# A change to a kernel

A Trainium2 kernel in Tile for eight cores. Each change is traced through the code before it is run; then its result is given, and at the end why.

## The inputs

From the reference program:

~~~python
D_MODEL = 1024
BATCH = 1
SEQ = 2048
DEPTH = 2
DEC_BATCH = 1
DEC_SEQ = 512
PAST_LEN = 128
GLA_HEADS = 4
GLA_DK = 128
GLA_DV = 128
GLA_KW = GLA_HEADS * GLA_DK
GLA_WIDTH = GLA_HEADS * GLA_DV
GLA_RANK = 16
GLA_TAU = 16.0
GLA_CHUNK = 64
SWA_HEADS = 8
SWA_KV_HEADS = 2
SWA_GROUP = SWA_HEADS // SWA_KV_HEADS
SWA_HD = 64
SWA_WIDTH = SWA_HEADS * SWA_HD
SWA_KVW = SWA_KV_HEADS * SWA_HD
WINDOW = 128
BLOCK = 128
REL_BUCKETS = 32
REL_MAX_DIST = 128
CONV_WIDTH = D_MODEL
CONV_K = 3
DN_ALPHA = (2 * DEPTH) ** 0.25
DN_BETA = (8 * DEPTH) ** -0.25
LN_EPS = 1e-5
NORM_EPS = 1e-6
N_EVEN = (DEPTH + 1) // 2
N_ODD = DEPTH // 2
EVEN_SPLITS = (GLA_KW, GLA_KW, GLA_WIDTH, GLA_WIDTH, 2 * GLA_RANK, SWA_WIDTH, SWA_KVW, SWA_KVW, SWA_WIDTH)
EVEN_IN = sum(EVEN_SPLITS)
EVEN_MIX = GLA_WIDTH + SWA_WIDTH
ODD_IN = 4 * CONV_WIDTH
kernel_name = "hybrid_gla_swa_shortconv_encoder"
_drawn_inputs = setup_float32
def setup_float32(seed: int = 0) -> dict:
    key = jax.random.key(0)
    ks = jax.random.split(key, 20)
    nrm = lambda k, shape, s: jax.random.normal(k, shape, jnp.float32) * s
    return {
        "x_prompt": nrm(ks[0], (BATCH, SEQ, D_MODEL), 1.0),
        "x_sample": nrm(ks[1], (DEC_BATCH, DEC_SEQ, D_MODEL), 1.0),
        "w_in_even": nrm(ks[2], (N_EVEN, D_MODEL, EVEN_IN), D_MODEL ** -0.5),
        "gla_w_up_fwd": nrm(ks[3], (N_EVEN, GLA_RANK, GLA_KW), GLA_RANK ** -0.5),
        "gla_b_fwd": nrm(ks[4], (N_EVEN, GLA_KW), 0.01),
        "gla_w_up_bwd": nrm(ks[5], (N_EVEN, GLA_RANK, GLA_KW), GLA_RANK ** -0.5),
        "gla_b_bwd": nrm(ks[6], (N_EVEN, GLA_KW), 0.01),
        "gla_norm_g": 1.0 + nrm(ks[7], (N_EVEN, GLA_DV), 0.01),
        "swa_sink": nrm(ks[8], (N_EVEN, SWA_HEADS), 0.5),
        "rel_bias": nrm(ks[9], (REL_BUCKETS, SWA_HEADS), 0.5),
        "w_out_even": nrm(ks[10], (N_EVEN, EVEN_MIX, D_MODEL), EVEN_MIX ** -0.5 * DN_BETA),
        "w_in_odd": nrm(ks[11], (N_ODD, D_MODEL, ODD_IN), D_MODEL ** -0.5),
        "conv_w": nrm(ks[12], (N_ODD, CONV_K, CONV_WIDTH), CONV_K ** -0.5),
        "w_out_odd": nrm(ks[13], (N_ODD, CONV_WIDTH, D_MODEL), CONV_WIDTH ** -0.5 * DN_BETA),
        "ln_g": 1.0 + nrm(ks[14], (DEPTH, D_MODEL), 0.01),
        "ln_b": nrm(ks[15], (DEPTH, D_MODEL), 0.01),
    }
def setup_float32(seed=0):
    import zlib
    import numpy as np
    out = dict(_drawn_inputs(seed))
    spreads = {}
    factors = {'gla_w_up_fwd': 4.976,
     'gla_b_fwd': 26.457,
     'gla_w_up_bwd': 4.897,
     'gla_b_bwd': 24.829,
     'gla_norm_g': 27.114,
     'swa_sink': 64.0,
     'rel_bias': 7.166,
     'ln_g': 3.842,
     'ln_b': 3.696}
    for name, (base, spread) in spreads.items():
        noise = np.random.default_rng([zlib.crc32(name.encode()), seed]).standard_normal(out[name].shape)
        drawn = base * np.exp(spread * noise) if base else spread * noise
        out[name] = jnp.asarray(drawn.astype(out[name].dtype))
    for name, factor in factors.items():
        out[name] = (out[name] * factor).astype(out[name].dtype)
    return out
def setup_inputs():
    return {k: jnp.asarray(v).astype(jnp.bfloat16) for k, v in setup_float32(0).items()}
~~~

## The kernel

This version passes the check below. Parts that the changes do not touch are left out, as marked.

~~~python
import math
import numpy as np
from concourse import bass, mybir
from concourse.libnrt import (
    PhysicalAddress,
    get_dma_mask_from_physical,
    logical_to_physical_core_id,
)
from concourse.kernels.custom_comms.operand import DstId, remote_transfer
BF = mybir.dt.bfloat16
F32 = mybir.dt.float32
AF = mybir.ActivationFunctionType
ALU = mybir.AluOpType
AX = mybir.AxisListType
POOL = mybir.EngineType.Pool
SP = mybir.EngineType.SP
NEG = -30000.0
SILU_SET = "silu_and_others"
RT2 = math.sqrt(2.0)
def input_shard_spec():
    return {"x_prompt": (None, "core_a", None), "x_sample": (None, "core_a", None)}
def _np_bf16():
    import ml_dtypes
    return ml_dtypes.bfloat16
def _bucket_onehot():
    m = np.arange(512)
# ... lines 27 to 35 left out
    for i in range(512):
        if n[i] <= 128:
            oh[bucket[i], i] = 1.0
        else:
            oh[32, i] = 1.0
    return oh
def _const_bf():
    p = np.arange(128)
    ident = np.eye(128)
    flip = np.eye(128)[::-1]
    t, i = p[:, None], p[None, :]
    mf = np.where((t > 63) & (t <= i), 1.0, 0.0) - np.where((t > i) & (t <= 63), 1.0, 0.0)
    mb = np.where((t >= i) & (t < 64), 1.0, 0.0) - np.where((t >= 64) & (t < i), 1.0, 0.0)
    hv = np.stack([p < 64, p >= 64], 1).astype(np.float64)
    ones = np.full((128, 128), 1.0 / 128)
    return np.concatenate(
        [ident, flip, -mf / 16, -mb / 16, -hv / 16, ones, _bucket_onehot()], 1
    ).astype(np.float32)
C_ID, C_FL, C_MF, C_MB, C_HV, C_ON, C_OH = 0, 128, 256, 384, 512, 514, 642
C_END = 642 + 512
def kernel(tc, ins, outs):
    nc = tc.nc
    bfnp = _np_bf16()
    cst_d = nc.inline_tensor(_const_bf().astype(bfnp), name="cst_tab")
    msk = np.where(np.arange(128)[:, None] > np.arange(128)[None, :], 1, 0)
    msk_d = nc.inline_tensor(np.tile(msk, (1, 4)).astype(np.uint8), name="mask_tab")
    pen = np.zeros((8, 2), np.float32)
# ... lines 63 to 65 left out
    tdram = nc.dram_tensor("tdram", [2, 512], BF)
    ph = {}
    def core_id(arm, r):
        key = (arm.node_id_4 & 1, arm.logical - arm.logical % 8 + r)
        if key not in ph:
            ph[key] = logical_to_physical_core_id(key[1], key[0], trn_type="TRN2")
        return ph[key]
    def sends(arm, cc, items):
        me = arm.pa.phys
        order = sorted(range(len(items)), key=lambda k: bin(get_dma_mask_from_physical(me, core_id(arm, items[k][0]))).count("1"))
        taken, out = 0, [None] * len(items)
        for k in order:
            r, src, dst, sem, n = items[k]
            pd = core_id(arm, r)
            free = get_dma_mask_from_physical(me, pd) & ~taken
# ... lines 81 to 85 left out
            out[k] = remote_transfer(
# ... lines 87 to 89 left out
                src=src,
                dst=dst,
            )
        cc.remote_dma_fused(out)
    from contextlib import ExitStack
    top = ExitStack()
    with top:
        cpool = top.enter_context(tc.sbuf_pool(name="consts", bufs=1))
        psA = top.enter_context(tc.psum_pool(name="psA", bufs=4))
        psT = top.enter_context(tc.psum_pool(name="psT", bufs=2))
        psS = top.enter_context(tc.psum_pool(name="psS", bufs=2))
        pid = nc.sync.partition_id()
        hh = pid % 4
        cst = cpool.tile([128, C_END], BF, name="cst")
        ident = cst[:, C_ID : C_ID + 128]
        mask = cpool.tile([128, 512], mybir.dt.uint8, name="mask")
        pent = cpool.tile([128, 2], F32, name="pent")
        wo = cpool.tile([128, 8, 1024], BF, name="wo")
        wi1 = cpool.tile([128, 4, 8, 512], BF, name="wi1")
        lnT = cpool.tile([128, 2, 8], BF, name="lnT")
        lnTf = cpool.tile([128, 2, 8], F32, name="lnTf")
        cw = cpool.tile([128, 3, 8], BF, name="cw")
        cwf = cpool.tile([128, 3, 8], F32, name="cwf")
        RY = cpool.tile([128, 8, 320], BF, name="RY")
        RF = cpool.tile([128, 2, 128], BF, name="RF")
        RG = cpool.tile([128, 2, 128], BF, name="RG")
        RH = cpool.tile([64, 2, 128], BF, name="RH")
        RV = cpool.tile([128, 2, 64], BF, name="RV")
        xo = cpool.tile([128, 3, 1024], BF, name="xo")
        xT1 = cpool.tile([128, 8, 324], BF, name="xT1")
        x1 = xo
        RE = cpool.tile([128, 2, 16], BF, name="RE")
        RJ = cpool.tile([128, 16], BF, name="RJ")
        epst = cpool.tile([128, 1], F32, name="epst")
        nc.gpsimd.memset(epst[:], 1e-6)
        lnsc = cpool.tile([128, 1], F32, name="lnsc")
        nc.gpsimd.memset(lnsc[:], math.log(128.0 ** -0.5))
        mhalf = cpool.tile([128, 1], F32, name="mhalf")
# ... lines 128 to 130 left out
        def after(inst, names):
            for nm in names:
                tc.add_manual_dep(
                    inst.ins, nm,
                    mybir.DependencyInfo(mybir.DependencyClass.NoSync, mybir.DependencyReason.DATA),
                    reason="activation table order",
                )
        def evac(out, in_, scale=None, eng=None):
            if eng is None:
                acts["n"] += 1
                eng = "a" if acts["n"] % 2 else "v"
            if eng == "a":
                if scale is None:
                    nc.scalar.activation(out, in_, AF.Copy)
                else:
                    nc.scalar.activation(out, in_, AF.Copy, scale=scale)
            else:
                if scale is None:
                    nc.vector.tensor_copy(out, in_)
                else:
                    nc.vector.tensor_scalar_mul(out, in_, scale)
        l0 = ExitStack()
        bpool = l0.enter_context(tc.sbuf_pool(name="attn", bufs=1))
        wk = l0.enter_context(tc.sbuf_pool(name="work", bufs=3))
        pa_ = ExitStack()
        apool = pa_.enter_context(tc.sbuf_pool(name="proj", bufs=1, side="right"))
        xp_ = ExitStack()
        xpool = xp_.enter_context(tc.sbuf_pool(name="xtok", bufs=8))
        wA = apool.tile([128, 8, 6, 128], BF, name="wA")
        wV = apool.tile([128, 8, 192], BF, name="wV")
        wup = bpool.tile([128, 256], BF, name="wup")
        rb = bpool.tile([128, 2], BF, name="rb")
        snk = bpool.tile([128, 2], BF, name="snk")
        snf = bpool.tile([128, 2], F32, name="snf")
        ng = bpool.tile([128, 1], BF, name="ng")
        ngf = bpool.tile([128, 1], F32, name="ngf")
        W = ins["w_in_even"][0]
        def wcols(off, n):
            return W[:, bass.ds(off, n)].rearrange("(k p) c -> p k c", p=128)
        XP, XS = ins["x_prompt"][0], ins["x_sample"][0]
        xg = [xpool.tile([128, 1024], BF, name="xg") for _ in range(10)]
        nc.gpsimd.memset(wA[:, :, 0, 96:128], 0.0)
        nc.gpsimd.memset(wup[:], 0.0)
        nc.gpsimd.memset(rb[:], 0.0)
        nc.gpsimd.memset(rb[32:64, :], NEG)
        def xload(t, e):
            src = XP[128 * t : 128 * t + 128, :] if t < 8 else XS[128 * (t - 8) : 128 * (t - 8) + 128, :]
            e.dma_start(out=xg[t][:], in_=src)
# ... lines 179 to 191 left out
        WI = ins["w_in_odd"][0].rearrange("(k p) (b f c) -> f b p k c", p=128, b=4, c=512)
        ldma.close()
        pid_g = nc.gpsimd.partition_id()
        hg = pid_g % 4
        q_ = nc.gpsimd
        q_.dma_start(out=rb[0:32, :], in_=ins["rel_bias"][:, bass.ds(hg * 2, 2)])
        q_.dma_start(out=wup[64:80, 0:128], in_=ins["gla_w_up_fwd"][0][:, bass.ds(hg * 128, 128)])
        q_.dma_start(out=wup[80:96, 128:256], in_=ins["gla_w_up_bwd"][0][:, bass.ds(hg * 128, 128)])
        q_.dma_start(out=wup[96:97, 0:128], in_=ins["gla_b_fwd"][:, bass.ds(hg * 128, 128)])
        q_.dma_start(out=wup[96:97, 128:256], in_=ins["gla_b_bwd"][:, bass.ds(hg * 128, 128)])
        q_.dma_start(out=snk[:], in_=ins["swa_sink"][0, bass.ds(hg * 2, 2)].partition_broadcast(128))
        q_.dma_start(out=pent[:], in_=pen_d[bass.ds(pid_g, 1), :].flatten().partition_broadcast(128))
        q_.dma_start(out=ng[:], in_=ins["gla_norm_g"][0].rearrange("(p o) -> p o", o=1))
        q_.dma_start(out=mask[:], in_=msk_d[:])
        nc.gpsimd.tensor_scalar(snf[:], snk[:], -1.0, None, ALU.mult)
        nc.gpsimd.tensor_scalar(ngf[:], ng[:], 0.5, None, ALU.mult)
        brev = bpool.tile([128, 2, 384], BF, name="brev")
        bias = bpool.tile([128, 2, 3, 384], BF, name="bias")
        def make_bias1():
            T2 = bpool.tile([2, 512], BF, name="T2")
            pt = psS.tile([128, 512], F32, name="sm", tag="sm")
            nc.tensor.matmul(pt[0:2, :], lhsT=rb[:, :], rhs=cst[:, C_OH : C_OH + 512], start=True, stop=True)
            nc.vector.tensor_scalar_mul(T2[:], pt[0:2, :], -1.0)
            nc.sync.dma_start(out=tdram[:], in_=T2[:])
            nc.sync.dma_start(out=wA[:, :, 5, :], in_=wcols(hh * 128 + 2848, 128))
            for a in range(2):
                nc.sync.dma_start(out=brev[:, a, :], in_=bass.AP(tdram, a * 512, [[1, 128], [1, 384]]))
            nc.sync.dma_start(out=wA[:, :, 2, :], in_=wcols(hh * 128, 128))
            nc.sync.dma_start(out=wA[:, :, 3, :], in_=wcols(hh * 128 + 512, 128))
            nc.sync.dma_start(out=wA[:, :, 4, :], in_=wcols(hh * 128 + 1536, 128))
        def make_bias2():
            for a in range(2):
                pb = psS.tile([128, 512], F32, name="sm", tag="sm")
                nc.tensor.matmul(pb[:, 0:384], lhsT=cst[:, C_FL : C_FL + 128], rhs=brev[:, a, :], start=True, stop=True)
                evac(bias[:, a, 0, :], pb[:, 0:384], eng="a" if a else "v")
                nc.gpsimd.tensor_scalar(bias[:, a, 1, 0:128], bias[:, a, 0, 0:128], pent[:, 0:1], None, ALU.add)
                nc.gpsimd.tensor_copy(bias[:, a, 1, 128:384], bias[:, a, 0, 128:384])
            for a in range(2):
                nc.gpsimd.tensor_copy(bias[:, a, 2, 0:256], bias[:, a, 0, 0:256])
                nc.gpsimd.tensor_scalar(bias[:, a, 2, 256:384], bias[:, a, 0, 256:384], pent[:, 1:2], None, ALU.add)
        xT = apool.tile([128, 8, 1280], BF, name="xT")
        kgd = bpool.tile([128, 14, 128], BF, name="kgd")
        sq = [bpool.tile([128, 1280], BF, name=f"sq{a}") for a in range(2)]
        sqf = bpool.tile([128, 1280], BF, name="sqf")
        vG = bpool.tile([128, 10, 128], BF, name="vG")
        vS = bpool.tile([128, 12, 192], BF, name="vS")
        zG = bpool.tile([128, 1280], BF, name="zG")
        zS = bpool.tile([128, 1280], BF, name="zS")
# ... lines 240 to 250 left out
        def proj(w, g, n):
            p = psA.tile([128, 512], F32, name="mm", tag="mm")
            for k in range(8):
                nc.tensor.matmul(
                    p[:, 0:n], lhsT=wA[:, k, w, :], rhs=xT[:, k, g * 512 : g * 512 + n],
                    start=(k == 0), stop=(k == 7),
                )
            return p
        spl = bpool.tile([128, 10, 256], BF, name="spl")
        chunk_k = [1, 2, 3, 4, 5, 6, 7, 8, 11, 12]
        lact = ExitStack()
        lact.enter_context(tc.manual_schedule(engines={mybir.EngineType.Activation, mybir.EngineType.PE, SP}))
        def xtr(t):
            if t % 2:
                tp = psS.tile([128, 1024], BF, name="tpx", tag="sm")
            else:
                tp = psT.tile([128, 1024], BF, name="tp", tag="tp")
            for k in range(8):
                nc.tensor.transpose(tp[:, k * 128 : k * 128 + 128], xg[t][:, k * 128 : k * 128 + 128], ident)
            tpv = tp[:].rearrange("p (k c) -> p k c", k=8)
            evac(xT[:, 0:4, t * 128 : t * 128 + 128], tpv[:, 0:4, :], eng="v")
            evac(xT[:, 4:8, t * 128 : t * 128 + 128], tpv[:, 4:8, :], eng="a")
        def kgd_proj(g):
            p = proj(0, g, 512 if g < 2 else 256)
            if g < 2:
                c0 = 1 + 4 * g
                evac(kgd[0:96, c0 : c0 + 4, :], p[0:96, :].rearrange("p (c t) -> p c t", t=128), eng="v")
            else:
                evac(kgd[0:96, 11:13, :], p[0:96, 0:256].rearrange("p (c t) -> p c t", t=128), eng="v")
        gn = (512, 512, 256)
        def z_proj(w, zt, g):
            n = gn[g]
            p = proj(w, g, n)
            ez = wk2.tile([128, 512], F32, name="ez", bufs=1)
            exps.append(nc.scalar.activation(ez[:, 0:n], p[:, 0:n], AF.Tanh, scale=0.5).ins.name)
            nc.vector.scalar_tensor_tensor(
                out=zt[:, g * 512 : g * 512 + n], in0=ez[:, 0:n], scalar=1.0, in1=p[:, 0:n],
                op0=ALU.add, op1=ALU.mult,
            )
        hs = bpool.tile([128, 10, 4], F32, name="hs")
        X = bpool.tile([128, 2, 12], F32, name="X")
        XD = bpool.tile([128, 2, 12], F32, name="XD")
        XW = bpool.tile([128, 2, 12], F32, name="XW")
        def chunk_decays():
            hs_p = psS.tile([128, 512], F32, name="sm", tag="sm")
            for c in range(10):
                for d in range(2):
                    o = c * 4 + d * 2
                    nc.tensor.matmul(
                        hs_p[:, o : o + 2], lhsT=spl[:, c, d * 128 : d * 128 + 128], rhs=cst[:, C_HV : C_HV + 2],
                        start=True, stop=True,
                    )
            nc.vector.tensor_copy(hs[:], hs_p[:, 0:40].rearrange("p (c x) -> p c x", x=4))
            for c0, n, e0 in ((0, 8, 0), (8, 2, 9)):
                for d in range(2):
                    lo, hi = 2 * d, 2 * d + 1
                    nc.gpsimd.tensor_copy(X[:, d, e0 : e0 + 1], hs[:, c0, lo : lo + 1])
                    nc.gpsimd.tensor_add(X[:, d, e0 + 1 : e0 + n], hs[:, c0 : c0 + n - 1, hi], hs[:, c0 + 1 : c0 + n, lo])
                    nc.gpsimd.tensor_copy(X[:, d, e0 + n : e0 + n + 1], hs[:, c0 + n - 1, hi : hi + 1])
            exps.append(nc.scalar.activation(XD[:], X[:], AF.Exp).ins.name)
        def prefix_decays():
            for c0, n, e0 in ((0, 8, 0), (8, 2, 9)):
                nc.gpsimd.tensor_copy(XW[:, 0, e0 : e0 + 1], XD[:, 0, e0 : e0 + 1])
                for e in range(e0 + 1, e0 + n):
                    nc.gpsimd.tensor_mul(XW[:, 0, e : e + 1], XW[:, 0, e - 1 : e], XD[:, 0, e : e + 1])
                nc.gpsimd.tensor_copy(XW[:, 1, e0 + n : e0 + n + 1], XD[:, 1, e0 + n : e0 + n + 1])
                for e in range(e0 + n - 1, e0, -1):
                    nc.gpsimd.tensor_mul(XW[:, 1, e : e + 1], XW[:, 1, e + 1 : e + 2], XD[:, 1, e : e + 1])
        wz = bpool.tile([128, 512], BF, name="wz")
        nc.vector.memset(wz[:], 0.0)
        pw = psA.tile([128, 512], F32, name="mm", tag="mm")
        for _ in range(6):
            nc.tensor.matmul(pw[:], lhsT=wz[:, 0:128], rhs=wz[:], start=True, stop=True)
        for t in range(4):
            xtr(t)
        kgd_proj(0)
        def gates(c2):
            p = psA.tile([128, 512], F32, name="mm", tag="mm")
            for j in range(2):
                nc.tensor.matmul(
                    p[:, j * 256 : j * 256 + 256], lhsT=kgd[:, chunk_k[2 * c2 + j], :], rhs=wup[:],
                    start=True, stop=True,
                )
            nc.scalar.activation(
                spl[:, 2 * c2 : 2 * c2 + 2, :], p[:].rearrange("p (c d) -> p c d", c=2), AF.Softplus, scale=-1.0
            )
        for t in range(4, 8):
            xtr(t)
# ... lines 339 to 347 left out
        for g in range(3):
            n = gn[g]
            o = g * 512
            p = proj(1, g, n)
            evac(sq[0][0:64, o : o + n], p[0:64, 0:n], scale=-0.125, eng="v")
            evac(sqf[64:128, o : o + n], p[64:128, 0:n], scale=-0.125, eng="a")
            nc.sync.dma_start(out=sq[1][0:64, o : o + n], in_=sqf[64:128, o : o + n])
            if g == 0:
# ... lines 356 to 373 left out
        def v_proj(ti):
            p = psA.tile([128, 512], F32, name="mm", tag="mm")
            for k in range(8):
                nc.tensor.matmul(
                    p[:, 0:192], lhsT=xT[:, k, ti * 128 : ti * 128 + 128], rhs=wV[:, k, :],
                    start=(k == 0), stop=(k == 7),
                )
            evac(vG[:, ti, :], p[:, 0:128], eng="a")
            evac(vS[:, ti, 64:128], p[:, 128:192], eng="v")
        xp_.close()
        lr = ExitStack()
        dpool = lr.enter_context(tc.sbuf_pool(name="late", bufs=1, reuse_waits="tile"))
        wk2 = lr.enter_context(tc.sbuf_pool(name="work2", bufs=2, reuse_waits="tile"))
        SF = dpool.tile([128, 2, 128], BF, name="SF")
        SG = dpool.tile([128, 2, 128], BF, name="SG")
        YG = bpool.tile([128, 4, 320], BF, name="YG")
        YS = bpool.tile([128, 4, 320], BF, name="YS")
        qd = [bpool.tile([128, 1280], BF, name=f"qd{d}") for d in range(2)]
        kd = [bpool.tile([128, 1280], BF, name=f"kd{d}") for d in range(2)]
        Sx = [bpool.tile([128, 385], F32, name=f"Sx{i}") for i in range(4)]
# ... lines 394 to 396 left out
        BO = (1, 2, 3, 4, 5, 6, 0, 7, 8, 9)
        def swa_a(u):
# ... lines 399 to 404 left out
            pS = psA.tile([128, 512], F32, name="mm", tag="mm")
            nc.tensor.matmul(
                pS[:, 0:384], lhsT=sq[a][:, b * 128 : b * 128 + 128],
                rhs=kgd[:, kc : kc + 3, :].rearrange("p c t -> p (c t)"), start=True, stop=True,
            )
            S = Sx[u % 4]
            mx = wk.tile([128, 1], F32, name="mx")
            nc.vector.tensor_tensor_reduce(
                out=S[:, 0:384], in0=pS[:, 0:384], in1=bias[:, a, var, :], scale=1.0,
                scalar=snf[:, a : a + 1], op0=ALU.add, op1=ALU.min, accum_out=mx[:],
            )
            swa_st[u] = [S, mx]
        def swa_b(u):
            S, mx = swa_st[u]
            P = wk.tile([128, 385], BF, name="P", bufs=4)
            den = wk.tile([128, 1], F32, name="den")
            exps.append(nc.scalar.activation(P[:], S[:], AF.Exp, bias=mx[:], scale=-1.0, accum_out=den[:]).ins.name)
            rd = wk.tile([128, 1], F32, name="rd")
            nc.vector.reciprocal(rd[:], den[:])
            dg = wk.tile([128, 128], BF, name="dg", bufs=4)
            nc.vector.tensor_scalar_mul(dg[:], ident, rd[:])
            swa_st[u] = [P, dg]
        def swa_c(u):
            P, dg = swa_st[u]
            tp = psT.tile([128, 512], F32, name="tpf", tag="tp")
            for j in range(3):
                nc.tensor.matmul(
                    tp[:, j * 128 : j * 128 + 128], lhsT=P[:, j * 128 : j * 128 + 128], rhs=dg[:],
                    start=True, stop=True,
                )
            PT = wk.tile([128, 384], BF, name="PT", bufs=6)
            evac(PT[:], tp[:, 0:384], eng="a")
            swa_st[u] = PT
        def swa_d(bi):
# ... lines 439 to 442 left out
            po = psS.tile([128, 512], F32, name="sm", tag="sm")
            m = 0
            for a in range(2):
                for j in range(3):
# ... lines 447 to 451 left out
                    lo = 64 if a == 0 else 0
                    nc.tensor.matmul(
                        po[:, 0:128], lhsT=vS[:, vt, lo : lo + 128], rhs=swa_st[2 * bi + a][:, j * 128 : j * 128 + 128],
                        start=(m == 0), stop=(m == 5),
                    )
                    m += 1
            if seq == 0:
                nc.vector.scalar_tensor_tensor(
                    out=YS[:, b // 2, (b % 2) * 128 : (b % 2) * 128 + 128], in0=po[:, 0:128], scalar=0.5,
                    in1=zS[:, b * 128 : b * 128 + 128], op0=ALU.mult, op1=ALU.mult,
                )
            else:
                nc.vector.scalar_tensor_tensor(
                    out=YS[:, 2 * bl : 2 * bl + 2, 256:320], in0=po[:, 0:128].rearrange("p (d t) -> p d t", d=2),
                    scalar=0.5, in1=zS[:, b * 128 : b * 128 + 128].rearrange("p (d t) -> p d t", d=2),
                    op0=ALU.mult, op1=ALU.mult,
                )
        def swa_step(i):
            if i < 20:
                swa_a(i)
            if 0 <= i - 1 < 20:
                swa_b(i - 1)
            if 0 <= i - 3 < 20:
                swa_c(i - 3)
            if i - 5 >= 0 and (i - 5) % 2 == 1 and i - 5 < 20:
                swa_d((i - 5) // 2)
# ... lines 478 to 482 left out
        def dexp(g):
            n = gn[g]
            o = g * 512
            for d in range(2):
                p = psA.tile([128, 512], F32, name="mm", tag="mm")
                for j in range(n // 128):
                    nc.tensor.matmul(
                        p[:, j * 128 : j * 128 + 128], lhsT=spl[:, g * 4 + j, d * 128 : d * 128 + 128],
                        rhs=cst[:, C_MF + 128 * d : C_MF + 128 * d + 128], start=True, stop=True,
                    )
                exps.append(nc.scalar.activation(kd[d][:, o : o + n], p[:, 0:n], AF.Exp, scale=-1.0).ins.name)
                exps.append(nc.scalar.activation(qd[d][:, o : o + n], p[:, 0:n], AF.Exp, bias=lnsc[:]).ins.name)
        def gproj(w, t_, g):
            n = gn[g]
            o = g * 512
            p = proj(w, g, n)
            for d in range(2):
                nc.vector.scalar_tensor_tensor(
                    out=t_[d][:, o : o + n], in0=t_[d][:, o : o + n], scalar=1e30, in1=p[:, 0:n],
                    op0=ALU.min, op1=ALU.mult,
                )
        kt_ = [dpool.tile([128, 10, 128], BF, name=f"kt{d}") for d in range(2)]
        def ktrans(g, d):
            tp = psT.tile([128, 1024], BF, name="tp", tag="tp")
            n = 4 if g < 2 else 2
            for j in range(n):
                c = g * 4 + j
                nc.tensor.transpose(tp[:, j * 128 : j * 128 + 128], kd[d][:, c * 128 : c * 128 + 128], ident)
            evac(kt_[d][:, g * 4 : g * 4 + n, :], tp[:, 0 : n * 128].rearrange("p (c t) -> p c t", t=128), eng="v" if d else "a")
        U = [dpool.tile([128, 10, 128], BF, name=f"U{d}") for d in range(2)]
        def chain(step):
            for d in range(2):
                for q_, (c0, n, e0) in enumerate(((0, 8, 0), (8, 2, 9))):
                    if step >= n:
                        continue
                    c = c0 + step if d == 0 else c0 + n - 1 - step
                    p = psS.tile([128, 512], F32, name="sm", tag="sm")
                    first = step == 0
                    if not first:
                        nc.tensor.matmul(p[:, 0:128], lhsT=ident, rhs=U[d][:, c, :], start=True, stop=False)
                    nc.tensor.matmul(p[:, 0:128], lhsT=kt_[d][:, c, :], rhs=vG[:, c, :], start=first, stop=True)
                    last = step == n - 1
                    e = e0 + (c - c0) + 1 if d == 0 else e0 + (c - c0)
                    if last:
                        dst = (SF if d == 0 else SG)[:, q_, :]
                    else:
                        dst = U[d][:, c + 1 if d == 0 else c - 1, :]
                    if d == 0:
                        nc.vector.tensor_scalar_mul(dst, p[:, 0:128], XD[:, d, e : e + 1])
                    else:
                        nc.scalar.activation(dst, p[:, 0:128], AF.Copy, scale=XD[:, d, e : e + 1])
        Pm = dpool.tile([128, 1280], BF, name="Pm")
        qw = [dpool.tile([128, 1280], BF, name=f"qw{d}") for d in range(2)]
        def qweight(c):
            for d in range(2):
                if c < 8:
                    e = c if d == 0 else c + 1
                else:
                    e = 9 + c - 8 if d == 0 else 9 + c - 8 + 1
                (nc.vector if d else nc.gpsimd).tensor_scalar(
                    qw[d][:, c * 128 : c * 128 + 128], qd[d][:, c * 128 : c * 128 + 128], XW[:, d, e : e + 1], None, ALU.mult
                )
        def score(g):
            nch = 4 if g < 2 else 2
            n = nch * 128
            o = g * 512
            pf = psA.tile([128, 512], F32, name="mm", tag="mm")
            pb = psA.tile([128, 512], F32, name="mm", tag="mm")
            for d, p in ((0, pf), (1, pb)):
                for j in range(nch):
                    c = (o // 128 + j) * 128
                    nc.tensor.matmul(
                        p[:, j * 128 : j * 128 + 128], lhsT=kd[d][:, c : c + 128], rhs=qd[d][:, c : c + 128],
                        start=True, stop=True,
                    )
            nc.scalar.activation(Pm[:, o : o + n], pf[:, 0:n], AF.Copy)
            nc.vector.copy_predicated(Pm[:, o : o + n], mask[:, 0:n], pb[:, 0:n])
        def qproj(g):
            gproj(2, qd, g)
            for c in range(4 * g, 4 * g + gn[g] // 128):
                qweight(c)
        def kproj(g):
            gproj(3, kd, g)
        def kt2(g):
            ktrans(g, 0)
            ktrans(g, 1)
        def send_states():
            for arm in tc.SwitchCoreId([POOL], n=256):
                r = arm.logical % 8
                if r < 4:
                    sends(arm, cc, [(r ^ 4, SF[:], RF[:], semS, 8)])
                else:
                    sends(arm, cc, [(r ^ 4, SG[:], RG[:], semS, 8)])
        def send_edges():
            for arm in tc.SwitchCoreId([POOL], n=256):
                r = arm.logical % 8
                ka, kb, va, vb = (8, 12, 7, 9) if r < 4 else (1, 11, 0, 8)
                sends(
                    arm, cc,
                    [(r ^ 4, kgd[0:64, c, :], RH[:, i, :], semH, 2) for i, c in enumerate((ka, kb))]
                    + [(r ^ 4, vS[:, c, 64:128], RV[:, i, :], semH, 2) for i, c in enumerate((va, vb))],
                )
            cc.wait_inc(semH, 8, acquire=[RH[:], RV[:]])
            for q_, cs in ((0, (0, 9)), (1, (10, 13))):
                for c in cs:
                    nc.gpsimd.tensor_copy(kgd[0:64, c, :], RH[:, q_, :])
            nc.gpsimd.tensor_copy(vS[:, 10:12, 64:128], RV[:])
        fill = [(0.8, v_proj, 0), (0.6, dexp, 0), (0.8, v_proj, 7), (0.8, v_proj, 8), (0.8, v_proj, 9), (0.0, send_edges)]
        fill += [(0.8, v_proj, 1), (0.8, v_proj, 2), (2.1, z_proj, 5, zS, 0), (0.6, dexp, 1)]
        fill += [(0.8, v_proj, t) for t in range(3, 7)]
        fill += [(2.1, kproj, 0), (0.6, kt2, 0), (0.4, dexp, 2), (2.1, kproj, 1), (2.1, z_proj, 5, zS, 1)]
        fill += [(0.6, kt2, 1), (1.0, kproj, 2), (0.4, kt2, 2)]
        fill += [(0.4, chain, 0), (2.1, qproj, 0), (0.4, chain, 1), (1.0, z_proj, 5, zS, 2), (0.4, chain, 2)]
        fill += [(0.6, score, 0), (0.4, chain, 3), (2.1, z_proj, 4, zG, 0), (0.4, chain, 4), (2.1, qproj, 1)]
        fill += [(0.4, chain, 5), (0.6, score, 1), (0.4, chain, 6), (2.1, z_proj, 4, zG, 1), (0.4, chain, 7), (0.0, send_states)]
        fill += [(1.0, z_proj, 4, zG, 2), (1.0, qproj, 2), (0.3, score, 2)]
        total = sum(f[0] for f in fill)
        st, acc = 0, 0.0
        for w_, fn, *args in fill:
            fn(*args)
            acc += w_
            while st < 26 * acc / (total - 2.0) - 0.5 and st < 26:
                swa_step(st)
                st += 1
        pa_.close()
        w2pool = top.enter_context(tc.sbuf_pool(name="w2", bufs=1, side="right", reuse_waits="tile"))
        wi2 = w2pool.tile([128, 4, 8, 512], BF, name="wi2")
        lnb = w2pool.tile([128, 4, 1024], BF, name="lnb")
        cc.wait_inc(semS, 8, acquire=[RF[:], RG[:]])
        while st < 26:
            swa_step(st)
            st += 1
        for arm in tc.SwitchCoreId([POOL], n=256):
            r = arm.logical % 8
# ... lines 617 to 620 left out
        for g in range(3):
# ... lines 622 to 624 left out
            p = psT.tile([128, 512], F32, name="go", tag="tp")
            for j in range(nch):
                c = g * 4 + j
                sl = slice(j * 128, j * 128 + 128)
                cs = slice(c * 128, c * 128 + 128)
                nc.tensor.matmul(p[:, sl], lhsT=vG[:, c, :], rhs=Pm[:, cs], start=(j == 0), stop=False)
                if c not in (0, 8):
                    nc.tensor.matmul(p[:, sl], lhsT=U[0][:, c, :], rhs=qd[0][:, cs], start=False, stop=False)
                if c not in (7, 9):
                    nc.tensor.matmul(p[:, sl], lhsT=U[1][:, c, :], rhs=qd[1][:, cs], start=False, stop=False)
            sq_ = 0 if g < 2 else 1
            nc.tensor.matmul(p[:, 0:n], lhsT=RF[:, sq_, :], rhs=qw[0][:, o : o + n], start=False, stop=False)
            nc.tensor.matmul(p[:, 0:n], lhsT=RG[:, sq_, :], rhs=qw[1][:, o : o + n], start=False, stop=True)
            ob = wk2.tile([128, 512], BF, name="ob", bufs=1)
            sqr = wk2.tile([128, 512], BF, name="sqr", bufs=1)
            nc.scalar.activation(sqr[:, 0:n], p[:, 0:n], AF.Square)
            nc.vector.scalar_tensor_tensor(
                out=ob[:, 0:n], in0=p[:, 0:n], scalar=ngf[:], in1=zG[:, o : o + n], op0=ALU.mult, op1=ALU.mult
            )
            pv = psS.tile([128, 512], F32, name="sm", tag="sm")
            nc.tensor.matmul(pv[:, 0:n], lhsT=cst[:, C_ON : C_ON + 128], rhs=sqr[:, 0:n], start=True, stop=True)
            rs = wk2.tile([128, 512], BF, name="rs", bufs=1)
            ls = wk2.tile([128, 512], F32, name="ls", bufs=1)
            after(nc.scalar.activation(ls[:, 0:n], pv[:, 0:n], AF.Ln, bias=epst[:]), [pre.ins.name])
            nc.scalar.activation(rs[:, 0:n], ls[:, 0:n], AF.Exp, scale=-0.5)
            if g < 2:
                nc.vector.tensor_mul(
# ... lines 652 to 667 left out
        def l0_mm(t, m, ro, ks):
            for i in range(2):
                if (t, i) not in l0sum:
                    if t < 2:
                        l0sum[t, i] = psA.tile([128, 512], F32, name="mm", tag="mm")
                    else:
                        l0sum[t, i] = psS.tile([128, 512], F32, name="sm", tag="sm")
                for k in ks:
                    nc.tensor.matmul(
                        l0sum[t, i][0:m, :], lhsT=RY[:, k, ro : ro + m], rhs=wo[:, k, i * 512 : i * 512 + 512],
                        start=(k == 4), stop=(k == 3),
                    )
# ... lines 680 to 693 left out
        wo1 = ep.tile([128, 8, 1024], BF, name="wo1")
        nc.gpsimd.tensor_copy(wo1[0:1, 0, 0:1], RY[0:1, 0, 0:1])
        nc.sync.dma_start(out=wo1[:], in_=ins["w_out_odd"][0].rearrange("(k p) c -> p k c", p=128))
        OB = [ep.tile([128, 8, 1024], BF, name="OB0"), wo, ep.tile([128, 4, 1024], BF, name="OB2")]
# ... lines 698 to 700 left out
        nrm0 = [ep.tile([128, 1024], BF, name=f"nrm{t}") for t in range(3)]
        def stats(t, m, psums, res, table):
            r = lw.tile([128, 1024], F32, name="r")
            sm = lw.tile([128, 2], F32, name="sm")
            ss2 = lw.tile([128, 2], F32, name="ss2")
            rsq = lw.tile([128, 512], BF, name="rsq", bufs=1)
            for i in range(2):
                h = slice(i * 512, i * 512 + 512)
                nc.vector.scalar_tensor_tensor(
                    out=r[0:m, h], in0=res[0:m, t, h], scalar=RT2,
                    in1=psums[i][0:m, :], op0=ALU.mult, op1=ALU.add, accum_out=sm[0:m, i : i + 1],
                )
                nc.scalar.activation(rsq[0:m, :], r[0:m, h], AF.Square, accum_out=ss2[0:m, i : i + 1])
            vb = lw.tile([128, 1], F32, name="vb")
            nc.vector.tensor_scalar(vb[0:m, :], ss2[0:m, 0:1], 1.0 / 1024, 1e-5, ALU.mult, ALU.add)
            mv = lw.tile([128, 1], F32, name="mv")
            nc.vector.tensor_scalar(mv[0:m, :], sm[0:m, 0:1], sm[0:m, 1:2], 1.0 / 1024, ALU.add, ALU.mult)
            ve = lw.tile([128, 1], F32, name="ve")
            nc.vector.scalar_tensor_tensor(
                out=ve[0:m, :], in0=mv[0:m, :], scalar=mv[0:m, :], in1=vb[0:m, :], op0=ALU.mult, op1=ALU.subtract,
                reverse1=True,
            )
            rstd = lw.tile([128, 1], F32, name="rstd")
            if table:
                lv = lw.tile([128, 1], F32, name="lv")
                i0 = nc.scalar.activation(lv[0:m, :], ss2[0:m, 1:2], AF.Ln, scale=1.0 / 1024, bias=ve[0:m, :])
                after(i0, table)
                i1 = nc.scalar.activation(rstd[0:m, :], lv[0:m, :], AF.Exp, scale=-0.5)
                lnexp.append(i1.ins.name)
            else:
                v2 = lw.tile([128, 1], F32, name="v2")
                nc.vector.scalar_tensor_tensor(
                    out=v2[0:m, :], in0=ss2[0:m, 1:2], scalar=1.0 / 1024, in1=ve[0:m, :], op0=ALU.mult, op1=ALU.add,
                )
                nc.gpsimd.tensor_tensor(rstd[0:m, :], v2[0:m, :], mhalf[0:m, :], ALU.pow)
            return r, mv, rstd
        lnexp = []
        for t, m, ro, xc in tiles:
# ... lines 739 to 741 left out
            r, mv, rstd = stats(t, m, ps, xo, [pre.ins.name])
            nc.vector.tensor_scalar(n[0:m, :], r[0:m, :], mv[0:m, 0:1], rstd[0:m, :], ALU.subtract, ALU.mult)
            tp = psT.tile([128, 1024], BF, name="tp", tag="tp")
            for k in range(8):
                nc.tensor.transpose(tp[:, k * 128 : k * 128 + m], n[0:m, k * 128 : k * 128 + 128], cst[0:m, C_ID : C_ID + m])
            for k in range(8):
                if t == 1 and k % 2:
                    nc.scalar.activation(
                        xT1[:, k, xc : xc + m], tp[:, k * 128 : k * 128 + m], AF.Identity,
                        scale=lnTf[:, 0, k : k + 1], bias=lnTf[:, 1, k : k + 1],
                    )
                else:
# ... lines 754 to 763 left out
        def proj1(f, b_, c0, c1, pool=psA, tag="mm"):
            w = wi1 if f < 4 else wi2
            p = pool.tile([128, 512], F32, name=tag, tag=tag)
            for k in range(8):
                nc.tensor.matmul(
                    p[:, 0 : c1 - c0], lhsT=w[:, b_, k, (f % 4) * 128 : (f % 4) * 128 + 128], rhs=xT1[:, k, c0:c1], start=(k == 0), stop=(k == 7)
                )
            return p
# ... lines 772 to 776 left out
        tb = ep.tile([128, 8, 324], BF, name="tb")
        te = ep.tile([128, 2, 2, 8], BF, name="te")
        gg = ep.tile([128, 8, 324], BF, name="gg")
        cv = ep.tile([128, 8, 324], BF, name="cv")
        for c0, c1 in ((0, 129), (129, 324)):
          n = c1 - c0
          for f in range(8):
            pc = proj1(f, 1, c0, c1)
            cg = lw.tile([128, 324], BF, name="cg")
# ... lines 786 to 790 left out
            a = lw.tile([128, 322], BF, name="ca")
            nc.scalar.activation(a[:], tb[:, f, 0:322], AF.Copy, scale=cwf[:, 0, f : f + 1])
            b2 = lw.tile([128, 322], BF, name="cb")
# ... lines 794 to 800 left out
        for e, (c0, c1) in enumerate(((1, 259), (256, 322))):
# ... lines 802 to 814 left out
        def out_tile(t, m, xc):
            ps = []
            for i in range(2):
                p = psT.tile([128, 512], F32, name="ot", tag="tp")
                for k in range(8):
                    nc.tensor.matmul(
                        p[0:m, :], lhsT=gg[:, k, xc : xc + m], rhs=wo1[:, k, i * 512 : i * 512 + 512],
                        start=(k == 0), stop=(k == 7),
                    )
                ps.append(p)
            return stats(t, m, ps, x1, [pre3.ins.name] if t == 2 else None)
        def out_apply(t, m, r, mv, rstd):
            last = t == 2
            nb = lw.tile([128, 1], F32, name="nb")
            nc.vector.tensor_scalar(nb[0:m, :], mv[0:m, :], rstd[0:m, :], -1.0, ALU.mult, ALU.mult)
            y = lw.tile([128, 1024], BF, name="y")
            yo = ep.tile([128, 1024], BF, name=f"yo{t}")
# ... lines 832 to 877 left out
        ew = ep.tile([128, 2, 2, 8], F32, name="ew")
        for e, (w_, c0, c1) in enumerate(((0, 1, 259), (2, 256, 322))):
# ... lines 880 to 882 left out
        for blk, (c0, c1) in enumerate(((1, 129), (129, 257), (259, 323))):
            n = c1 - c0
            per = 512 // n
            def bank_proj(f, b_, banks):
                if f % per == 0:
                    banks.append(psA.tile([128, 512], F32, name="mm", tag="mm"))
                w = wi1 if f < 4 else wi2
                o = (f % per) * n
                for k in range(8):
                    nc.tensor.matmul(
                        banks[-1][:, o : o + n], lhsT=w[:, b_, k, (f % 4) * 128 : (f % 4) * 128 + 128],
                        rhs=xT1[:, k, c0:c1], start=(k == 0), stop=(k == 7),
                    )
            zz = lw.tile([128, 1024], BF, name="zz")
# ... lines 897 to 927 left out
~~~

## The check

Each version is built for the chip and then run in the instruction-level simulator with its race detector on. The run must end, and the outputs must be finite and agree with the reference within bounds. A version can fail by a data race, a semaphore race, a deadlock, NaN or inf, wrong values, a read of memory that it has not written, or a refusal by the build. The simulator fills memory that was never written with NaN and refuses most reads of bytes that still belong to an earlier tile. Tile gives a tile its slot at its first write; tiles of one tag take their slots in the order in which the code first writes them, while other ready work may be reordered; a deadlock over slots is found when the kernel is built. The race detector takes semaphore waits and drains, with what follows from them, as order. Queue order serves between TensorE's matmuls and transposes, except in the row-tile case below; on another engine it does not order a compute instruction's write after an earlier compute instruction's read, whatever the distance. It also counts as data races, when nothing orders them, two engines on one PSUM bank and 32-partition quadrant, reads included; two matmuls from different row tiles of one tiling mode into one bank and quadrant; and two Pool instructions in which different Q7 cores both read or both write the same 16 partitions, the cores being counted from each operand's start partition. A wait on an engine's compute instruction covers its earlier compute instructions. Most reads of SBUF or PSUM bytes last written under another tensor's name are refused, padding included.

## Change 1, to the kernel above

~~~diff
--- before.py
+++ after.py
@@ -156,6 +156,8 @@
         apool = pa_.enter_context(tc.sbuf_pool(name="proj", bufs=1, side="right"))
         xp_ = ExitStack()
         xpool = xp_.enter_context(tc.sbuf_pool(name="xtok", bufs=8))
+        wz = bpool.tile([128, 512], BF, name="wz")
+        nc.vector.memset(wz[:], 0.0)
         wA = apool.tile([128, 8, 6, 128], BF, name="wA")
         wV = apool.tile([128, 8, 192], BF, name="wV")
         wup = bpool.tile([128, 256], BF, name="wup")
@@ -316,8 +318,6 @@
                 nc.gpsimd.tensor_copy(XW[:, 1, e0 + n : e0 + n + 1], XD[:, 1, e0 + n : e0 + n + 1])
                 for e in range(e0 + n - 1, e0, -1):
                     nc.gpsimd.tensor_mul(XW[:, 1, e : e + 1], XW[:, 1, e + 1 : e + 2], XD[:, 1, e : e + 1])
-        wz = bpool.tile([128, 512], BF, name="wz")
-        nc.vector.memset(wz[:], 0.0)
         pw = psA.tile([128, 512], F32, name="mm", tag="mm")
         for _ in range(6):
             nc.tensor.matmul(pw[:], lhsT=wz[:, 0:128], rhs=wz[:], start=True, stop=True)
@@ -510,27 +510,42 @@
                 nc.tensor.transpose(tp[:, j * 128 : j * 128 + 128], kd[d][:, c * 128 : c * 128 + 128], ident)
             evac(kt_[d][:, g * 4 : g * 4 + n, :], tp[:, 0 : n * 128].rearrange("p (c t) -> p c t", t=128), eng="v" if d else "a")
         U = [dpool.tile([128, 10, 128], BF, name=f"U{d}") for d in range(2)]
-        def chain(step):
-            for d in range(2):
-                for q_, (c0, n, e0) in enumerate(((0, 8, 0), (8, 2, 9))):
-                    if step >= n:
-                        continue
-                    c = c0 + step if d == 0 else c0 + n - 1 - step
-                    p = psS.tile([128, 512], F32, name="sm", tag="sm")
-                    first = step == 0
-                    if not first:
-                        nc.tensor.matmul(p[:, 0:128], lhsT=ident, rhs=U[d][:, c, :], start=True, stop=False)
-                    nc.tensor.matmul(p[:, 0:128], lhsT=kt_[d][:, c, :], rhs=vG[:, c, :], start=first, stop=True)
-                    last = step == n - 1
-                    e = e0 + (c - c0) + 1 if d == 0 else e0 + (c - c0)
-                    if last:
-                        dst = (SF if d == 0 else SG)[:, q_, :]
-                    else:
-                        dst = U[d][:, c + 1 if d == 0 else c - 1, :]
-                    if d == 0:
-                        nc.vector.tensor_scalar_mul(dst, p[:, 0:128], XD[:, d, e : e + 1])
-                    else:
-                        nc.scalar.activation(dst, p[:, 0:128], AF.Copy, scale=XD[:, d, e : e + 1])
+        W = [dpool.tile([128, 10, 128], BF, name=f"W{d}") for d in range(2)]
+        kv = {}
+        def kv_mm(items):
+            p = psA.tile([128, 512], F32, name="mm", tag="mm")
+            for j, (d, c) in enumerate(items):
+                nc.tensor.matmul(
+                    p[:, j * 128 : j * 128 + 128], lhsT=kt_[d][:, c, :], rhs=vG[:, c, :], start=True, stop=True
+                )
+                kv[d, c] = p[:, j * 128 : j * 128 + 128]
+        def link(d, c):
+            c0, n, e0 = (0, 8, 0) if c < 8 else (8, 2, 9)
+            prev = c - 1 if d == 0 else c + 1
+            if not c0 <= prev < c0 + n:
+                nc.vector.tensor_copy(W[d][:, c, :], kv[d, c])
+            else:
+                e = e0 + (prev - c0) + 1 if d == 0 else e0 + (prev - c0)
+                nc.vector.scalar_tensor_tensor(
+                    out=W[d][:, c, :], in0=W[d][:, prev, :], scalar=XD[:, d, e : e + 1], in1=kv[d, c],
+                    op0=ALU.mult, op1=ALU.add,
+                )
+                nc.gpsimd.tensor_scalar(U[d][:, c, :], W[d][:, prev, :], XD[:, d, e : e + 1], None, ALU.mult)
+            if c == (c0 + n - 1 if d == 0 else c0):
+                e = e0 + (c - c0) + 1 if d == 0 else e0 + (c - c0)
+                nc.vector.tensor_scalar_mul((SG if d else SF)[:, c0 // 8, :], W[d][:, c, :], XD[:, d, e : e + 1])
+        def chain(part):
+            if part == 2:
+                kv_mm([(0, 8), (1, 9), (0, 9), (1, 8)])
+                for i in range(2):
+                    link(0, 8 + i)
+                    link(1, 9 - i)
+                return
+            kv_mm([(0, 4 * part + i) for i in range(4)])
+            kv_mm([(1, 7 - 4 * part - i) for i in range(4)])
+            for i in range(4):
+                link(0, 4 * part + i)
+                link(1, 7 - 4 * part - i)
         Pm = dpool.tile([128, 1280], BF, name="Pm")
         qw = [dpool.tile([128, 1280], BF, name=f"qw{d}") for d in range(2)]
         def qweight(c):
@@ -590,12 +605,11 @@
         fill = [(0.8, v_proj, 0), (0.6, dexp, 0), (0.8, v_proj, 7), (0.8, v_proj, 8), (0.8, v_proj, 9), (0.0, send_edges)]
         fill += [(0.8, v_proj, 1), (0.8, v_proj, 2), (2.1, z_proj, 5, zS, 0), (0.6, dexp, 1)]
         fill += [(0.8, v_proj, t) for t in range(3, 7)]
-        fill += [(2.1, kproj, 0), (0.6, kt2, 0), (0.4, dexp, 2), (2.1, kproj, 1), (2.1, z_proj, 5, zS, 1)]
-        fill += [(0.6, kt2, 1), (1.0, kproj, 2), (0.4, kt2, 2)]
-        fill += [(0.4, chain, 0), (2.1, qproj, 0), (0.4, chain, 1), (1.0, z_proj, 5, zS, 2), (0.4, chain, 2)]
-        fill += [(0.6, score, 0), (0.4, chain, 3), (2.1, z_proj, 4, zG, 0), (0.4, chain, 4), (2.1, qproj, 1)]
-        fill += [(0.4, chain, 5), (0.6, score, 1), (0.4, chain, 6), (2.1, z_proj, 4, zG, 1), (0.4, chain, 7), (0.0, send_states)]
-        fill += [(1.0, z_proj, 4, zG, 2), (1.0, qproj, 2), (0.3, score, 2)]
+        fill += [(2.1, kproj, 0), (0.6, kt2, 0), (0.4, dexp, 2), (2.1, z_proj, 5, zS, 1), (2.1, kproj, 1)]
+        fill += [(0.6, kt2, 1), (0.6, chain, 0), (1.0, kproj, 2), (0.4, kt2, 2), (1.0, z_proj, 5, zS, 2), (0.6, chain, 1), (0.3, chain, 2), (0.0, send_states)]
+        fill += [(2.1, qproj, 0), (0.6, score, 0), (2.1, z_proj, 4, zG, 0)]
+        fill += [(2.1, qproj, 1), (0.6, score, 1), (2.1, z_proj, 4, zG, 1)]
+        fill += [(1.0, qproj, 2), (0.3, score, 2), (1.0, z_proj, 4, zG, 2)]
         total = sum(f[0] for f in fill)
         st, acc = 0, 0.0
         for w_, fn, *args in fill:
~~~

### Trace

**1. The hunks, in order.**
- Hunk 1 puts `wz` (bpool, [128,512] BF) and its Vector memset before `wA`.
- Hunk 2 removes them from just before `pw`.
- Hunk 3 removes `chain(step)` with its psS tiles, identity matmuls and ScalarE evacuations. It adds `W` (two [128,10,128] BF tiles in dpool), the dict `kv`, `kv_mm` (psA, tag "mm"), `link`, and `chain(part)` for parts 0 to 2. It touches `U`, `SF`, `SG`, `XD`, `kt_` and `vG`.
- Hunk 4 reorders `fill`: `z_proj(5, zS, 1)` comes before `kproj(1)`, there are three `chain` calls, and `send_states` (semS) comes before all `qproj`, `score` and zG work.

**2. Hunks 1 and 2.** Is `wz` written before it is read? `nc.vector.memset(wz[:], 0.0)` now precedes the six warm-up matmuls by more code. The name, size and pool are unchanged, and bpool is already open. This closes.

**3. Recurrence, forward.** The old code wrote p = U[c] + kt·v, then U[c+1] = p·XD[e0+(c-c0)+1].
- Now `link(0,0)` has prev = -1, fails `c0 <= prev`, and copies kv into W[0][0].
- `link(0,1)`: prev = 0 and e = 1. W[1] = W[0]·XD[1] + kv and U[1] = W[0]·XD[1].
- `link(0,4)`: prev = 3 and e = 4, with W[3] from part 0.
- `link(0,7)`: e = 7, then SF[:,0] = W[7]·XD[8]. The old last e was 0+7+1 = 8, which agrees.
- For c=8: c0=8, n=2, e0=9, and prev = 7 is out of range, so it copies. For c=9: e = 10, then SF[:,1] uses XD[11], as the old code did.

**4. Recurrence, backward.** Old: U[c-1] = p·XD[e0+c-c0].
- `link(1,7)`: prev = 8 is not < 8, so it copies.
- `link(1,6)`: prev = 7 and e = 7, as before.
- `link(1,0)`: e = 1, then SG[:,0] = W[0]·XD[0]. `link(1,9)`: prev = 10 copies. `link(1,8)`: e = 10, then SG[:,1] uses XD[9].

`(SG if d else SF)[:, c0 // 8, :]` gives index 0 or 1. The values agree apart from one more bf16 rounding per link, of the same order as the old rounding of U. Decays multiply carried errors, so this does not grow.

**5. Is all of U written before the final loop reads it?** U[0] is written for 1..7 and 9, and U[1] for 0..6 and 8. The reads are guarded by `if c not in (0, 8)` and `if c not in (7, 9)`. The sets match exactly.

**6. PSUM in `kv_mm`.** Four matmuls write 128-column pieces, 512 fp32 in all, one full bank, each `start=True, stop=True`. Does the later start spoil the earlier piece? The Trainium skill's PSUM page says the first-matmul flag clears bits over the bank and leaves data alone; nothing accumulates afterwards. Part 0 fills (0,0..3), then (1,7..4). Part 1 has (0,4..7), then (1,3..0). Part 2 has (0,8),(1,9),(0,9),(1,8). Every `kv[d,c]` used by `link` is produced within the same part. Vector reads of a bank PE has written are ordered by the tracked dependency on that tile.

**7. Slots.** Part 0 takes two of four psA slots, and their readers are the eight links, which come before any further "mm" allocation. Could a link wait on a later PE instruction? It needs kv, W[prev] and XD. XD comes from `chunk_decays`, whose call lies in an omitted part; it is not in `fill`, and old and new `chain` both read it from the fill loop. The Pool writes of U read no PSUM and hold no slot. No cycle appears.

**8. Operand legality.** `scalar_tensor_tensor` has in0 = W (SBUF), scalar = XD (fp32 SBUF) and in1 = kv (PSUM): one PSUM input, and all start at partition 0. `nc.gpsimd.tensor_scalar(U..., W..., XD...)` is SBUF only. The Pool operands all start at partition 0, so each Q7 core meets its own partitions. No W column is rewritten after a Pool read. Cross-engine edges come from tile tracking.

**9. Inputs to the earlier chain.** `chain(0)` needs kt_ chunks 0 to 7, and `kt2(1)` precedes it. vG 0 to 9 are all written by the v_proj entries. `chain(2)` needs chunks 8 and 9, and `kt2(2)` precedes it. This closes.

**10. Does the new pacing call `swa_d` before its zS?** The new total is 35.0, so the bound is 26·acc/33 − 0.5.
- Step 6 (b=1) needs acc > 8.25. zS group 0 is done at 7.5, and the step is issued after `v_proj(3)` at 8.9.
- Step 8 (b=2) needs acc > 10.79, reached at 11.3 when v_proj 0 to 9 are all done.
- Step 12 (bi=3, b=4, zS group 1) needs acc > 15.87. After `dexp(2)` acc is 14.4 (bound 10.8). After `z_proj(5,zS,1)` it is 16.5 (bound 12.5), so the write comes first.
- Step 22 (b=8, group 2) needs acc > 28.55, and zS group 2 is done at 22.2.

No read precedes its write. `swa_d` is partly left out; only its printed zS, vS and YS lines are used.

**11. `send_states` earlier.** It follows `chain(2)`, the last writer of SF and SG. RF and RG have no printed local writer, and their readers follow `cc.wait_inc(semS, 8, acquire=[RF[:], RG[:]])`. The semaphore amounts are unchanged. Earlier arrival overwrites nothing read before. The body of `sends` is partly left out.

**12. Space.** W adds 5120 B. The peak comes with w2pool open. In bytes with 32 B padding:
- consts 70720; attn 59616; work 9120.
- late 1024+5120+5120+5120+2560+5120 = 24064.
- work2 2048+1024+1024+1024+2048 = 7168.
- w2 32768+8192 = 40960.

The sum is 211648, against about 208 KiB (the SBUF page's usable size). About 1,200 B stay free for whatever the omitted lines allocate. With the proj pool instead (35840) the sum is 206528. The printed tiles fit; the unseen ones cannot be added.

**13. Tables and order lists.** The removed ScalarE copies were not in `exps`, and XD's Exp stays in it. The new link work on Vector and Pool needs no activation table. PE, ScalarE and SP keep code order inside the `lact` region.

**14. Weighing.** Indices, writers, banks, pacing and sends all close. The remaining doubt is the margin of about 1,200 B, which only a hidden tile could break. The riskiest new access is the step-12 `swa_d` read of zS group 1, closed by moving `(2.1, z_proj, 5, zS, 1)` ahead of `kproj, 1`. The forecast is a pass.

Verdict before the run: it passes the check (chance of passing: 80 in 100).

### Result

The version passed the check.

## Why change 1 passed

A near version read memory that it had not written, or went out of bounds:

~~~text
concourse.bass_interp.WorkerFailure: Worker process crashed during simulation: 1 (exit code 1), 2 (exit code 1), 6 (exit code 1)
Worker 1 raised RuntimeError: Attempt to read data for sbuf tensor zS_211 (id: 56) accessed memory that's uninitialized
(The other workers' errors are in this exception's `raised`, and on stderr.)
~~~

From that version to this one:

~~~diff
--- before.py
+++ after.py
@@ -606,7 +606,7 @@
         fill += [(0.8, v_proj, 1), (0.8, v_proj, 2), (2.1, z_proj, 5, zS, 0), (0.6, dexp, 1)]
         fill += [(0.8, v_proj, t) for t in range(3, 7)]
-        fill += [(2.1, kproj, 0), (0.6, kt2, 0), (0.4, dexp, 2), (2.1, kproj, 1), (2.1, z_proj, 5, zS, 1)]
-        fill += [(0.6, kt2, 1), (0.6, chain, 0), (1.0, kproj, 2), (0.4, kt2, 2), (0.6, chain, 1), (0.3, chain, 2), (0.0, send_states)]
-        fill += [(2.1, qproj, 0), (0.6, score, 0), (1.0, z_proj, 5, zS, 2), (2.1, z_proj, 4, zG, 0)]
+        fill += [(2.1, kproj, 0), (0.6, kt2, 0), (0.4, dexp, 2), (2.1, z_proj, 5, zS, 1), (2.1, kproj, 1)]
+        fill += [(0.6, kt2, 1), (0.6, chain, 0), (1.0, kproj, 2), (0.4, kt2, 2), (1.0, z_proj, 5, zS, 2), (0.6, chain, 1), (0.3, chain, 2), (0.0, send_states)]
+        fill += [(2.1, qproj, 0), (0.6, score, 0), (2.1, z_proj, 4, zG, 0)]
         fill += [(2.1, qproj, 1), (0.6, score, 1), (2.1, z_proj, 4, zG, 1)]
         fill += [(1.0, qproj, 2), (0.3, score, 2), (1.0, z_proj, 4, zG, 2)]
~~~

The place most likely to break was the pacing loop. `swa_step` follows the accumulated weights, so `fill` decides whether a `swa_d` read of `zS` comes before its `z_proj`. The new total is 35.0, so step `st` is issued once acc exceeds (st + 0.5)·33/26. Step 12 makes the first group 1 read (`BO` entry 3, b = 4) and needs acc above 15.87.

After `dexp` 2, acc is 14.4. `(2.1, z_proj, 5, zS, 1)` comes next, so the write precedes step 12 in code.

In the near version `kproj, 1` stood there. It raised acc to 16.5 and issued step 12 with columns 512 to 639 of `zS` unwritten, matching "Attempt to read data for sbuf tensor zS_211". The message names no columns; group 1 follows from the arithmetic. The other moved entry, group 2, was in time in both: step 22 needs 28.56, against 25.8 in the near version and 22.2 here.

The original kernel also had `kproj, 1` first. Its total was 36.7, so step 12 needed 16.68, and 16.5 did not reach it. Shortening `chain` removed that margin.

Rule, from the code and message: a read must be issued in code after the local write that fills its bytes. The chain rewrite itself keeps every XD index and the U sets.

On a chip. No chip run of this version is shown, and a pass in the simulator leaves that open.

The trace in hindsight. Step 10 decided it: it recomputed the total (35.0) and placed step 12 after the `zS` group 1 write. It did not note that the original order would fail under the new total. The byte sums of step 12, the XD indices of steps 3 and 4 and the U sets of step 5 recount as stated. The pass settles the space doubt over unseen tiles (about 1,200 B left) and the slot cycle asked about in step 7, since a deadlock over slots is found when the kernel is built. Steps 7, 10, 11 and 12 rested partly on left-out lines: the `chunk_decays` call, `swa_d`, `sends` and hidden allocations.

To carry over. When a change alters the weights or entries of a list that paces another sequence, recompute the total and, for each consumer step, the accumulated weight at which it is issued against the entry that writes its data, entries whose order did not change included.
